# Rework of the first layer norm, of the up-projection's weight-sum and GELU scheduling, and of the last x1 transpose's position

A Trainium2 kernel in raw Bass, reviewed for correctness before it was run.

## The reference

~~~python
import jax
import jax.numpy as jnp
from jax import lax
import numpy as np
D_MODEL = 1024
BATCH = 1
SEQ = 1024
DEPTH = 1
HEAD_DIM = 64
BLOCK = 128
NEG_INF = -1e30
A_HEADS = 8
A_KV_HEADS = 2
A_WINDOW = 128
B_HEADS = 8
B_PATTERNS = ((128, 1), (512, 4), (2048, 16))
C_HEADS = 8
IDX_HEADS = 4
IDX_DIM = 64
TOPK_MAX = 256
D_HEADS = 8
N_BRANCH = 4
BRANCH_WIDTH = 8 * HEAD_DIM
N_ALIBI_HEADS = A_HEADS + B_HEADS + C_HEADS
D_FF = 2816
CONV_WIDTH = 3
LN_EPS = 1e-5
DEEPNORM_ALPHA = (2 * DEPTH) ** 0.25
DEEPNORM_BETA = (8 * DEPTH) ** -0.25
IN_SPLIT_SIZES = (
    A_HEADS * HEAD_DIM, A_KV_HEADS * HEAD_DIM, A_KV_HEADS * HEAD_DIM,
    B_HEADS * HEAD_DIM, B_HEADS * HEAD_DIM, B_HEADS * HEAD_DIM,
    C_HEADS * HEAD_DIM, HEAD_DIM, HEAD_DIM, IDX_HEADS * IDX_DIM, IDX_DIM, IDX_HEADS,
    D_HEADS * HEAD_DIM, D_HEADS * HEAD_DIM, D_HEADS * HEAD_DIM, D_HEADS,
)
IN_WIDTH = sum(IN_SPLIT_SIZES)
kernel_name = "hybrid_gated_parallel_mixer_deepnorm"
def layer_norm(x, g, b):
    xf = x.astype(jnp.float32)
    mu = jnp.mean(xf, axis=-1, keepdims=True)
    var = jnp.mean(jnp.square(xf - mu), axis=-1, keepdims=True)
    y = (xf - mu) * lax.rsqrt(var + LN_EPS) * g.astype(jnp.float32) + b.astype(jnp.float32)
    return y.astype(x.dtype)
def alibi_slopes():
    s = jnp.exp2(-8.0 * jnp.arange(1, N_ALIBI_HEADS + 1, dtype=jnp.float32) / N_ALIBI_HEADS)
    return s[0::3], s[1::3], s[2::3]
def banded_attention(q, k, v, slopes, max_dist, dist_scale, sinks=None):
    n, L, hq, hd = q.shape
    hkv = k.shape[2]
    g = hq // hkv
    nb = -(-L // BLOCK)
    pad = nb * BLOCK - L
    if pad:
        cfg = ((0, 0), (0, pad), (0, 0), (0, 0))
        q, k, v = jnp.pad(q, cfg), jnp.pad(k, cfg), jnp.pad(v, cfg)
    qb = q.reshape(n, nb, BLOCK, hkv, g, hd)
    kb = k.reshape(n, nb, BLOCK, hkv, hd)
    vb = v.reshape(n, nb, BLOCK, hkv, hd)
    kk = jnp.concatenate([jnp.concatenate([jnp.zeros_like(kb[:, :1]), kb[:, :-1]], axis=1), kb], axis=2)
    vv = jnp.concatenate([jnp.concatenate([jnp.zeros_like(vb[:, :1]), vb[:, :-1]], axis=1), vb], axis=2)
    s = jnp.einsum('nbqhgd,nbkhd->nbhgqk', qb, kk).astype(jnp.float32) * (hd ** -0.5)
    qi = jnp.arange(BLOCK)[:, None]
    ki = jnp.arange(2 * BLOCK)[None, :]
    dist = qi - ki + BLOCK
    first = (jnp.arange(nb) == 0)[:, None, None]
    valid = (dist >= 0) & (dist <= max_dist) & ~(first & (ki < BLOCK))
    s = s - slopes.reshape(hkv, g)[:, :, None, None] * (dist * dist_scale).astype(jnp.float32)
    s = jnp.where(valid[None, :, None, None], s, NEG_INF)
    m = jnp.max(s, axis=-1)
    if sinks is not None:
        sk = sinks.astype(jnp.float32).reshape(hkv, g)[:, :, None]
        m = jnp.maximum(m, sk)
    p = jnp.exp(s - m[..., None])
    l = jnp.sum(p, axis=-1)
    if sinks is not None:
        l = l + jnp.exp(sk - m)
    p = p / l[..., None]
    o = jnp.einsum('nbhgqk,nbkhd->nbqhgd', p.astype(v.dtype), vv).reshape(n, nb * BLOCK, hq, hd)[:, :L]
    m = m.transpose(0, 1, 4, 2, 3).reshape(n, nb * BLOCK, hq)[:, :L]
    l = l.transpose(0, 1, 4, 2, 3).reshape(n, nb * BLOCK, hq)[:, :L]
    return o, m, l
def dilated_attention(q, k, v, slopes):
    b, L, h, hd = q.shape
    outs, ms, ls = [], [], []
    for window, dil in B_PATTERNS:
        to_cls = lambda t: t.reshape(b, L // dil, dil, h, hd).transpose(0, 2, 1, 3, 4).reshape(b * dil, L // dil, h, hd)
        o, m, l = banded_attention(to_cls(q), to_cls(k), to_cls(v), slopes, window // dil, dil)
        outs.append(o.reshape(b, dil, L // dil, h, hd).transpose(0, 2, 1, 3, 4).reshape(b, L, h, hd))
        ms.append(m.reshape(b, dil, L // dil, h).transpose(0, 2, 1, 3).reshape(b, L, h))
        ls.append(l.reshape(b, dil, L // dil, h).transpose(0, 2, 1, 3).reshape(b, L, h))
    ms = jnp.stack(ms)
    w = jnp.stack(ls) * jnp.exp(ms - jnp.max(ms, axis=0, keepdims=True))
    o = jnp.sum(w[..., None] * jnp.stack(outs).astype(jnp.float32), axis=0) / jnp.sum(w, axis=0)[..., None]
    return o.astype(q.dtype)
def dsa_attention(q, k, v, iq, ik, iw, slopes, topk):
    b, L, h, hd = q.shape
    nb = L // BLOCK
    bidx = jnp.arange(b)[:, None, None]
    kpos = jnp.arange(L)
    def block(i):
        start = i * BLOCK
        qb = lax.dynamic_slice_in_dim(q, start, BLOCK, axis=1)
        iqb = lax.dynamic_slice_in_dim(iq, start, BLOCK, axis=1)
        iwb = lax.dynamic_slice_in_dim(iw, start, BLOCK, axis=1)
        qpos = start + jnp.arange(BLOCK)
        rel = jax.nn.relu(jnp.einsum('bqhd,bsd->bqhs', iqb, ik).astype(jnp.float32) * (IDX_DIM ** -0.5))
        score = jnp.einsum('bqh,bqhs->bqs', iwb.astype(jnp.float32), rel)
        score = jnp.where((kpos[None, :] <= qpos[:, None])[None], score, NEG_INF)
        _, idx = lax.top_k(score, topk)
        valid = idx <= qpos[None, :, None]
        kg = k[bidx, idx]
        vg = v[bidx, idx]
        s = jnp.einsum('bqhd,bqkd->bhqk', qb, kg).astype(jnp.float32) * (hd ** -0.5)
        dist = (qpos[None, :, None] - idx).astype(jnp.float32)
        s = s - slopes[None, :, None, None] * dist[:, None]
        s = jnp.where(valid[:, None], s, NEG_INF)
        p = jax.nn.softmax(s, axis=-1)
        return jnp.einsum('bhqk,bqkd->bqhd', p.astype(v.dtype), vg)
    o = lax.map(block, jnp.arange(nb))
    return o.transpose(1, 0, 2, 3, 4).reshape(b, L, h, hd)
def forgetting_attention(q, k, v, f_logit):
    b, L, h, hd = q.shape
    nb = L // BLOCK
    c = jnp.cumsum(jax.nn.log_sigmoid(f_logit.astype(jnp.float32)), axis=1).transpose(0, 2, 1)
    kpos = jnp.arange(L)
    def block(i):
        start = i * BLOCK
        qb = lax.dynamic_slice_in_dim(q, start, BLOCK, axis=1)
        cq = lax.dynamic_slice_in_dim(c, start, BLOCK, axis=2)
        qpos = start + jnp.arange(BLOCK)
        s = jnp.einsum('bqhd,bshd->bhqs', qb, k).astype(jnp.float32) * (hd ** -0.5)
        s = s + cq[..., None] - c[:, :, None, :]
        s = jnp.where((kpos[None, :] <= qpos[:, None])[None, None], s, NEG_INF)
        p = jax.nn.softmax(s, axis=-1)
        return jnp.einsum('bhqs,bshd->bqhd', p.astype(v.dtype), v)
    o = lax.map(block, jnp.arange(nb))
    return o.transpose(1, 0, 2, 3, 4).reshape(b, L, h, hd)
def token_mixer(x, w_in, b_forget, sinks, w_branch, w_gate, b_gate, w_out):
    b, L, _ = x.shape
    offsets = np.cumsum(IN_SPLIT_SIZES)[:-1].tolist()
    (aq, ak, av, bq, bk, bv, cq, ck, cv, ciq, cik, ciw, dq, dk, dv, df) = jnp.split(x @ w_in, offsets, axis=-1)
    heads = lambda t, n: t.reshape(b, L, n, HEAD_DIM)
    slopes_a, slopes_b, slopes_c = alibi_slopes()
    topk = min(TOPK_MAX, L // 4)
    o_a, _, _ = banded_attention(heads(aq, A_HEADS), heads(ak, A_KV_HEADS), heads(av, A_KV_HEADS),
                                 slopes_a, A_WINDOW - 1, 1, sinks)
    o_b = dilated_attention(heads(bq, B_HEADS), heads(bk, B_HEADS), heads(bv, B_HEADS), slopes_b)
    o_c = dsa_attention(heads(cq, C_HEADS), ck, cv, ciq.reshape(b, L, IDX_HEADS, IDX_DIM), cik, ciw,
                        slopes_c, topk)
    o_d = forgetting_attention(heads(dq, D_HEADS), heads(dk, D_HEADS), heads(dv, D_HEADS), df + b_forget)
    branches = jnp.stack([o.reshape(b, L, BRANCH_WIDTH) for o in (o_a, o_b, o_c, o_d)], axis=2)
    proj = jnp.einsum('bsnk,nkd->bsnd', branches, w_branch)
    gates = jax.nn.sigmoid(x @ w_gate + b_gate).reshape(b, L, N_BRANCH, D_MODEL)
    merged = jnp.sum(gates * proj, axis=2)
    return merged @ w_out
def conv_glu_ffn(x, w_up, w_ffn_gate, conv_w, conv_b, w_down):
    L = x.shape[1]
    a = x @ w_up
    ap = jnp.pad(a, ((0, 0), (CONV_WIDTH - 1, 0), (0, 0)))
    a = conv_b + sum(conv_w[j] * ap[:, j:j + L] for j in range(CONV_WIDTH))
    return (jax.nn.gelu(a) * (x @ w_ffn_gate)) @ w_down
def setup_inputs(seed: int = 0) -> dict:
    key = jax.random.key(seed)
    ks = jax.random.split(key, 17)
    nrm = lambda k, shape, scale: jax.random.normal(k, shape, jnp.float32) * scale
    return {
        "x": nrm(ks[0], (BATCH, SEQ, D_MODEL), 1.0),
        "w_in": nrm(ks[1], (DEPTH, D_MODEL, IN_WIDTH), D_MODEL ** -0.5),
        "b_forget": jnp.linspace(1.0, 6.0, D_HEADS, dtype=jnp.float32)[None] + nrm(ks[2], (DEPTH, D_HEADS), 0.1),
        "sinks": nrm(ks[3], (DEPTH, A_HEADS), 0.5),
        "w_branch": nrm(ks[4], (DEPTH, N_BRANCH, BRANCH_WIDTH, D_MODEL), BRANCH_WIDTH ** -0.5),
        "w_gate": nrm(ks[5], (DEPTH, D_MODEL, N_BRANCH * D_MODEL), D_MODEL ** -0.5),
        "b_gate": nrm(ks[6], (DEPTH, N_BRANCH * D_MODEL), 0.1),
        "w_out": nrm(ks[7], (DEPTH, D_MODEL, D_MODEL), DEEPNORM_BETA * D_MODEL ** -0.5),
        "ln1_g": 1.0 + nrm(ks[8], (DEPTH, D_MODEL), 0.02),
        "ln1_b": nrm(ks[9], (DEPTH, D_MODEL), 0.02),
        "w_up": nrm(ks[10], (DEPTH, D_MODEL, D_FF), D_MODEL ** -0.5),
        "w_ffn_gate": nrm(ks[11], (DEPTH, D_MODEL, D_FF), D_MODEL ** -0.5),
        "conv_w": nrm(ks[12], (DEPTH, CONV_WIDTH, D_FF), CONV_WIDTH ** -0.5),
        "conv_b": nrm(ks[13], (DEPTH, D_FF), 0.02),
        "w_down": nrm(ks[14], (DEPTH, D_FF, D_MODEL), DEEPNORM_BETA * D_FF ** -0.5),
        "ln2_g": 1.0 + nrm(ks[15], (DEPTH, D_MODEL), 0.02),
        "ln2_b": nrm(ks[16], (DEPTH, D_MODEL), 0.02),
    }
def reference(x, w_in, b_forget, sinks, w_branch, w_gate, b_gate, w_out, ln1_g, ln1_b,
              w_up, w_ffn_gate, conv_w, conv_b, w_down, ln2_g, ln2_b):
    for l in range(DEPTH):
        y = token_mixer(x, w_in[l], b_forget[l], sinks[l], w_branch[l], w_gate[l], b_gate[l], w_out[l])
        x = layer_norm(DEEPNORM_ALPHA * x + y, ln1_g[l], ln1_b[l])
        y = conv_glu_ffn(x, w_up[l], w_ffn_gate[l], conv_w[l], conv_b[l], w_down[l])
        x = layer_norm(DEEPNORM_ALPHA * x + y, ln2_g[l], ln2_b[l])
    return x
_drawn_inputs = setup_inputs
def setup_inputs(seed=0):
    import zlib
    import numpy as np
    out = dict(_drawn_inputs(seed))
    spreads = {}
    factors = {'sinks': 6.62,
     'b_gate': 7.101,
     'ln1_g': 2.854,
     'ln1_b': 2.708,
     'conv_b': 8.0,
     'ln2_g': 2.863,
     'ln2_b': 2.858}
    for name, (base, spread) in spreads.items():
        noise = np.random.default_rng([zlib.crc32(name.encode()), seed]).standard_normal(out[name].shape)
        drawn = base * np.exp(spread * noise) if base else spread * noise
        out[name] = jnp.asarray(drawn.astype(out[name].dtype))
    for name, factor in factors.items():
        out[name] = (out[name] * factor).astype(out[name].dtype)
    return out
~~~

## The kernel before

This version passed the check below.

Parts that the change does not touch are left out, as marked.

~~~python
import math
from contextlib import ExitStack
import numpy as np
import concourse.bass as bass
from concourse import mybir
F32 = mybir.dt.float32
F32R = mybir.dt.float32r
BF16 = mybir.dt.bfloat16
U32 = mybir.dt.uint32
U8 = mybir.dt.uint8
ALU = mybir.AluOpType
ACT = mybir.ActivationFunctionType
P = 128
D_MODEL = 1024
SEQ = 1024
NTOK = SEQ // P
NKT = D_MODEL // P
HALF = 512
HD = 64
HEADS = 8
BRANCH_WIDTH = HEADS * HD
IDX_HEADS = 4
TOPK = 256
D_FF = 2816
NFF = D_FF // P
NCONV = 3
H_SLOTS = 8
LN_EPS = 1e-5
ALPHA = 2.0 ** 0.25
HUGE = 1e30
A, B, C, D = range(4)
SPLITS = (512, 128, 128, 512, 512, 512, 512, 64, 64, 256, 64, 4, 512, 512, 512, 8)
(AQ, AK, AV, BQ, BK, BV, CQ, CK, CV, IQ, IK, IW, DQ, DK, DV, DF) = np.cumsum((0,) + SPLITS[:-1]).tolist()
IN_WIDTH = sum(SPLITS)
Q_COL = {A: AQ, B: BQ, C: CQ, D: DQ}
K_COL = {A: AK, B: BK, D: DK}
V_COL = {A: AV, B: BV, D: DV}
SLOPE = [2.0 ** (-8.0 * j / 24) for j in range(1, 25)]
SLOPES = {A: SLOPE[0::3], B: SLOPE[1::3], C: SLOPE[2::3]}
SCALE = HD ** -0.5
IW_ROW = HD + HEADS
DIST0 = SEQ - P
FIRST_TOPK = TOPK // P
SC_OFF = {}
SC_COLS = 0
# ... lines 46 to 48 left out
NSC = NTOK - FIRST_TOPK
PT_SLOTS = 3
PROB_SLOTS = 3
MERGE_PARTS = {B: (4, 14, 5, 4), A: (4, 12, 3, 2), C: (0, 0, 0, 0), D: (0, 0, 0, 0)}
BRANCH_ORDER = (B, A, C, D)
PAIRS = HEADS // 2
O_TILES = BRANCH_WIDTH // P
O_SPLITS = O_TILES * len(BRANCH_ORDER)
DOWN_SPLITS = O_SPLITS + NKT
# ... lines 58 to 65 left out
GROUPS = [(0, 0), (0, 1), (0, 2), (0, 3), (1, 2), (1, 1), (1, 3), (1, 0)]
NGROUPS = len(GROUPS)
UNIT_ORDER = [(e, 2 * m + w) for e, m in GROUPS for w in range(2)]
# ... lines 69 to 88 left out
BANK_OF = [sorted(set(_banks), key=_banks.index).index(g) for g in _banks]
BANK_EDGE = first_and_last(BANK_OF)
HEAD_EDGE = first_and_last([e for e, i in UNIT_ORDER])
# ... lines 92 to 152 left out
PLACE = {1: 0, 2: 0, 6: 1, 7: 1, 4: 1, 5: 2, 3: 2}
PRODUCTS = ([(0, 1), (1, 1), (0, 2), (1, 2)] + [(n, p) for n in range(2) for p in (6, 5, 7, 3, 4)]
            + [(n, p) for n in range(2, NFF) for p in (1, 6, 2, 5, 7, 3, 4)])
AT = {np_: q for q, np_ in enumerate(PRODUCTS)}
OP_SLOTS = 8
OP_EARLY = 4
OP_AHEAD = 6
SUM_OF = {5: 0, 6: 1, 7: 2, 3: 3}
COMBINED = {6: 1, 5: 2, 7: 3, 3: 4, 4: 5}
LAST = NFF - 1
T_MADE = {5: 1, 6: 2, 7: 3, 4: 4}
ROWS = [t + 4 * u for t in range(4) for u in range(2)]
def pieces(n, size=HALF):
    return [(s, min(size, n - s)) for s in range(0, n, size)]
def build_layer(nc, x, w_in, b_forget, sinks, w_branch, w_gate, b_gate, w_out, ln1_g, ln1_b,
                w_up, w_ffn_gate, conv_w, conv_b, w_down, ln2_g, ln2_b, out):
    STEPS = steps()
    ctx = ExitStack()
    def sem(name):
        return ctx.enter_context(nc.semaphore(name))
    def sb(name, shape, dt=F32, scope=ctx):
        return scope.enter_context(nc.sbuf_tensor(name, shape, dt))
    with ctx:
# ... lines 176 to 213 left out
        KB = 1024
# ... lines 215 to 238 left out
        pair = [ctx.enter_context(nc.psum_tensor(f"pair{k}", [P, 1024], F32)) for k in range(2)]
        chunk2 = ctx.enter_context(nc.psum_tensor("chunk2", [P, 1024], F32))
        obank2 = ctx.enter_context(nc.psum_tensor("obank2", [P, 1024], F32))
        chunk = [chunk2[:, 0:HALF], chunk2[:, HALF:1024]]
        obank = [obank2[:, 0:HALF], obank2[:, HALF:1024]]
        c_dram = nc.dram_tensor("c_forget", [HEADS, SEQ], F32, kind="Internal").ap()
        x1_dram = nc.dram_tensor("x1_rows", [SEQ, D_MODEL], F32, kind="Internal").ap()
        h_dram = nc.dram_tensor("hidden", [D_FF, SEQ], F32, kind="Internal").ap()
# ... lines 247 to 329 left out
        tile_released = []
        def ln_stat(t):
            return stat[:, 16 + 24 * (t % 2):40 + 24 * (t % 2)]
        def prob_slot(br, u):
# ... lines 334 to 442 left out
        def _(pe):
# ... lines 444 to 637 left out
            for at, step in enumerate(STEPS):
# ... lines 639 to 713 left out
                elif kind == "outproj":
                    for _k in range(4, NKT):
                        skip_wo_tile()
                    def turn_x1(row):
                        j, second = row // 2, row % 2
                        pe.wait_ge(x1_ready, row + 1)
                        if not second and j:
                            pe.wait_ge(turned_free, j)
# ... lines 722 to 736 left out
                                pe.wait_ge(split_done, merged + k + 1)
                                pe.wait_ge(hi_ready, wo_ready[k])
                                pe.wait_ge(lo_ready, wo_ready[k])
                            for m, (a, w) in enumerate(((act_hi, 0), (act_hi, 1), (act_lo, 0))):
                                for s in (0, HALF):
                                    last = nc.tensor.matmul(dst[:, s:s + HALF], a[:, k, t * P:(t + 1) * P],
                                                            wo_tile(w, k)[:, s:s + HALF],
                                                            start=(k == 0 and m == 0), stop=(k == NKT - 1 and m == 2))
                        last.then_inc(pair_full[(row + 1) % 2], 1)
                        if 1 <= row < NTOK - 1:
                            turn_x1(row - 1)
                    outproj_done.append((pair_full[0], tiles[0].n))
                    splits.next(NKT)
                elif kind == "up":
                    for q, (n, p) in enumerate(PRODUCTS):
                        if q == AT[1, 2]:
                            turn_x1(NTOK - 1)
                        if n == 0:
                            pe.wait_ge(*{1: (b_ready, 10), 2: (b_ready, 11), 3: (b_ready, 12), 6: (t_lo, 13),
                                         5: (t_lo, 14), 7: (t_lo, 15), 4: (t_lo, 16)}[p])
                        if q == 0:
                            pe.wait_ge(pair_free[1], tiles[1].n)
                        elif (n, p) == (0, 6):
                            pe.wait_ge(pair_free[0], tiles[0].n)
                        elif (n, p) == (0, 5):
                            pe.wait_ge(turned_free, 4)
                        if p == 1 and n >= 2:
                            pe.wait_ge(second_taken, n - 1)
                        elif p == 2:
                            pe.wait_ge(first_taken, n + 1)
                        elif p == 6 and n >= 2:
# ... lines 768 to 786 left out
                elif kind == "down":
                    for half in range(2):
# ... lines 789 to 793 left out
                        for t, k in order:
# ... lines 795 to 800 left out
                            if k == 0 and half == 0:
                                pe.wait_ge(*((second_taken, NFF), (turned_free, 4), (combined, 5 * LAST + COMBINED[3]),
                                             (combined, 5 * NFF))[t])
                            elif k == 0:
# ... lines 805 to 818 left out
        def _(sp):
# ... lines 820 to 842 left out
            def store_h(n):
                sp.wait_ge(h_ready, n + 1)
                sp.dma_start(h_dram[n * P:(n + 1) * P, :], gelu_s[:, n % 2, :]).then_inc(h_stored[n % 2], 16)
            def load_h(n):
                half, k = n // NFF, n % NFF
                if n >= H_SLOTS:
                    sp.wait_ge(split_done, DOWN_SPLITS + n - H_SLOTS + 1)
                sp.wait_ge(h_stored[k % 2], 16 * (k // 2 + 1))
                sp.dma_start(h_slot(n), h_dram[k * P:(k + 1) * P, half_cols(half)]
                             ).then_inc(h_loaded[n % H_SLOTS], 16)
# ... lines 853 to 863 left out
            for step in STEPS[3:]:
# ... lines 865 to 885 left out
                if step[0] == "outproj":
# ... lines 887 to 891 left out
                    for row, t in enumerate(ROWS):
                        if row == NTOK - 1:
                            sp.wait_ge(*outproj_done[0])
                            for n in range(2):
                                load_gate(n)
                        sp.wait_ge(x1_ready, row + 1)
                        sp.dma_start(x1_dram[t * P:(t + 1) * P, :], mid[:, row, :]).then_inc(x1_stored[row], 16)
                if step[0] == "up":
                    load_down(0)
                    load_down(1)
                    for n in range(NFF):
                        if n + 2 < NFF:
                            sp.wait_ge(op_lo, AT[n, 4] + 1)
                            load_up(n + 2)
                            load_gate(n + 2)
                        if n == LAST:
                            sp.wait_ge(product_done, AT[LAST, 5] + 1)
                            for m in range(H_SLOTS):
                                load_h(m)
                        else:
                            store_h(n)
                if step[0] == "down":
                    for n in range(2 * NFF):
# ... lines 915 to 918 left out
                        if n == 3:
                            store_h(LAST)
                        t = n - 4
                        if 0 <= t < NTOK:
                            sp.wait_ge(product_done, len(PRODUCTS))
                            sp.wait_ge(x1_stored[ROWS.index(t)], 16)
                            if t >= 6:
                                for k in range(2):
                                    sp.wait_ge(h_stored[k], 16 * (NFF // 2))
                            sp.dma_start(mid[:, t, :], x1_dram[t * P:(t + 1) * P, :]).then_inc(x_loaded[t], 16)
            for t in range(NTOK):
# ... lines 930 to 936 left out
        def _(act):
# ... lines 938 to 973 left out
                    n, p = PRODUCTS[q]
                    if p in (1, 2):
                        act.wait_ge(up_loaded[n % 2], 16 * (n // 2 + 1))
                    elif p == 4:
                        act.wait_ge(gate_loaded[n % 2], 16 * (n // 2 + 1))
                    else:
                        act.wait_ge(sums_made, 4 * n + SUM_OF[p] + 1)
                    if q >= OP_SLOTS:
                        act.wait_ge(product_done, q - OP_SLOTS + 1)
                    nc.scalar.activation(operand(q, 0), operand_source(n, p), ACT.Copy).then_inc(op_hi, 1)
            def take_first(n):
                act.wait_ge(product_done, AT[n, 1] + 1)
                if n >= 2:
                    act.wait_ge(combined, 5 * (n - 2) + COMBINED[4])
                nc.scalar.activation(first_s[:, n % 2, :], product_place(n, 1), ACT.Copy).then_inc(first_taken, 1)
            def split_down(n):
                act.wait_ge(dn_loaded[n % 2], 16 * (n // 2 + 1))
                if n >= 2:
                    act.wait_ge(*down_released(n - 2))
                nc.scalar.activation(dn_hi[:, n % 2, :], dn_raw[:, n % 2, :], ACT.Copy).then_inc(dn_hi_ready, 1)
            def ln_root(t):
                act.wait_ge(vec_part, vparts.next())
                part(ln_stat(t)[:, 4:5], ln_stat(t)[:, 3:4], ACT.Sqrt)
            def ln_normalise(t):
                act.wait_ge(vec_part, vparts.next())
                part(mid[:, t, :], mid[:, t, :], ACT.Identity, scale=ln_stat(t)[:, 2:3], bias=ln_stat(t)[:, 5:6])
            def layer_norm(t):
                ln_root(t)
                ln_normalise(t)
            def split_h(n):
                if n >= H_SLOTS:
# ... lines 1005 to 1096 left out
            for step in STEPS:
# ... lines 1098 to 1198 left out
                elif kind == "outproj":
# ... lines 1200 to 1204 left out
                    def x1_hi(row):
# ... lines 1206 to 1210 left out
                        if not second:
                            act.wait_ge(b_ready, 3 * j + 1)
                            if j:
                                act.wait_ge(t_lo, 4 * j)
                            nc.scalar.activation(t_sum[:, 0, :], chunk[0], ACT.Copy).then_inc(t_base, 1)
                        else:
                            if j == 0:
                                act.wait_ge(lo_ready, len(ring_list))
                            else:
                                act.wait_ge(t_lo, 4 * j)
                                act.wait_ge(x1_stored[row - 3], 16)
                                act.wait_ge(x1_stored[row - 2], 16)
                            for i, p in enumerate((6, 5, 7, 4)):
                                act.wait_ge(t_made, 4 * j + T_MADE[p])
                                nc.scalar.activation(token_block(p, 0, j), t_source(p, row), ACT.Copy
                                                     ).then_inc(t_hi, 1)
                    for row in range(NTOK):
                        tiles[(row + 1) % 2].next()
                        if row >= 1:
                            x1_hi(row - 1)
                        if row == NTOK - 1:
                            take_first(0)
                        layer_norm(row)
                        if row in (5, 6):
                            operands(2 * row - 9)
                    take_first(1)
                    operands(AT[0, 5])
                    x1_hi(NTOK - 1)
                elif kind == "up":
                    for q in range(2, len(PRODUCTS)):
                        n, p = PRODUCTS[q]
                        operands(q + OP_AHEAD)
                        if p == 1:
                            take_first(n)
                        elif p == 7:
                            act.wait_ge(product_done, AT[n, 2] + 1)
                            if n >= 1:
                                act.wait_ge(conv_done, n)
                            nc.scalar.activation(up_s[:, 0:HALF], product_place(n, 2), ACT.Copy
                                                 ).then_inc(second_taken, 1)
                        elif p == 3:
                            if n == LAST:
                                split_h(0)
                                split_h(1)
                            act.wait_ge(second_taken, n + 1)
                            act.wait_ge(combined, 5 * n + COMBINED[3])
                            if n >= 1:
                                act.wait_ge(h_ready, n)
                            nc.scalar.activation(conv_s[:, :], up_s[:, :], ACT.Identity, scale=convw[:, 2, n:n + 1],
                                                 bias=convb[:, n:n + 1]).then_inc(conv_set, 1)
                        elif p == 4:
                            if n == LAST:
                                split_h(2)
                                split_h(3)
                            act.wait_ge(conv_done, n + 1)
                            if n >= 2:
                                act.wait_ge(h_stored[n % 2], 16 * (n // 2))
                            elif n == 0:
                                act.wait_ge(t_lo, 16)
                                act.wait_ge(x1_stored[NTOK - 2], 16)
                                act.wait_ge(x1_stored[NTOK - 1], 16)
                            nc.scalar.activation(gelu_s[:, n % 2, :], conv_s[:, :], ACT.Gelu_apprx_tanh
                                                 ).then_inc(gelu_done, 1)
                        if (n, p) in ((LAST - 1, 6), (LAST - 1, 5)):
                            split_down(p == 5)
                elif kind == "down":
                    for n in range(4, H_SLOTS):
                        split_h(n)
                    act.wait_ge(h_ready, NFF)
                    act.dma_start(conv_s[:, :], ln2_g[0].partition_broadcast(P)).then_inc(ln_loaded, 16)
                    act.dma_start(up_s[:, :], ln2_b[0].partition_broadcast(P)).then_inc(ln_loaded, 16)
                    for n in range(2 * NFF):
                        if n + 2 < 2 * NFF:
                            split_down(n + 2)
                        if n + H_SLOTS < 2 * NFF:
                            split_h(n + H_SLOTS)
                        if NFF <= n < NFF + 4:
                            layer_norm(n - NFF)
                    for t in range(4, NTOK + 1):
                        if t < NTOK:
                            ln_root(t)
                        if t > 4:
                            ln_normalise(t - 1)
        @block.gpsimd
        def _(pool):
# ... lines 1296 to 1299 left out
            def split_weights(n=1):
                for _ in range(n):
# ... lines 1302 to 1304 left out
                    nc.gpsimd.tensor_tensor(split_into(1, g), w_raw[:, g % 2, 0:kt * cols],
                                            split_into(0, g).bitcast(F32),
                                            ALU.subtract).then_inc(lo_ready, 1)
            ops = Tally()
            def operands(last):
                while ops.n <= min(last, len(PRODUCTS) - 1):
                    q = ops.next() - 1
                    pool.wait_ge(op_hi, q + 1)
                    nc.gpsimd.tensor_tensor(operand(q, 1), operand_source(*PRODUCTS[q]), operand(q, 0).bitcast(F32),
                                            ALU.subtract).then_inc(op_lo, 1)
            def split_down(n):
                pool.wait_ge(dn_hi_ready, n + 1)
                nc.gpsimd.tensor_tensor(dn_lo[:, n % 2, :], dn_raw[:, n % 2, :], dn_hi[:, n % 2, :].bitcast(F32),
                                        ALU.subtract).then_inc(dn_lo_ready, 1)
            own(nc.gpsimd.memset(ident[:], 0.0))
            own(nc.gpsimd.affine_select(out=ident[:], in_=ident[:], compare_op=ALU.not_equal, fill=1.0,
# ... lines 1321 to 1334 left out
            pool.wait_ge(params_loaded, 32)
            nc.gpsimd.tensor_scalar(sink_neg[:], sink[:], -1.0, None, ALU.mult).then_inc(consts_ready, 1)
            def normalise(br, j):
                pool.wait_ge(rsum_ready, sums.next())
                for u in (2 * j, 2 * j + 1):
                    n = units_of(br, 0)[u][4]
                    nc.gpsimd.tensor_scalar(prob_slot(br, u)[:, 0:n], prob_slot(br, u)[:, 0:n],
                                            att_stat(3, u), 1.0, ALU.mult, ALU.mult).then_inc(prob_ready, 1)
            needed = 0
            for step in STEPS:
# ... lines 1345 to 1361 left out
                if step[0] == "outproj":
                    for j in range(4):
                        if j == 3:
                            operands(AT[0, 5])
                        for i, p in enumerate((6, 5, 7, 4)):
                            pool.wait_ge(t_hi, 4 * j + i + 1)
                            nc.gpsimd.tensor_tensor(token_block(p, 1, j), t_source(p, 2 * j + 1),
                                                    token_block(p, 0, j).bitcast(F32), ALU.subtract).then_inc(t_lo, 1)
                        if j >= 1:
                            operands(2 * j - 1)
# ... lines 1372 to 1384 left out
        def _(dve):
# ... lines 1386 to 1398 left out
            def chunk_in():
                c = chunks.next() - 1
                dve.wait_ge(chunk_full, c + 1)
                return chunk[c % 2]
            def act_wrote():
                dve.wait_ge(act_part, parts.next())
            def forget_sums():
                rows = slice(HD, HD + HEADS)
                z, az, ones = prob[rows, 1, :], prob[rows, 0, :], bias[rows, :]
                own(nc.vector.tensor_scalar(z, staged[rows, :], forget[rows, :], None, ALU.add))
                nc.vector.scalar_tensor_tensor(az, z, -1.0, z, ALU.mult, ALU.max).then_inc(vec_part, 1)
                own(nc.vector.memset(ones, 1.0))
                act_wrote()
                own(nc.vector.scalar_tensor_tensor(z, z, 0.0, az, ALU.min, ALU.subtract))
                nc.vector.tensor_tensor_scan(az, ones, z, 0.0, ALU.mult, ALU.add).then_inc(c_ready, 1)
            def topk_search():
                flip, low, cand, hit = (stat[:, 24 + 8 * k:24 + 8 * k + NSC].bitcast(U32) for k in range(4))
# ... lines 1416 to 1521 left out
            def inverse(br, j):
                dve.wait_ge(exp_done, exps_done.next())
                if br == A:
                    own(nc.vector.tensor_tensor(att_pair(1, j), att_pair(1, j), att_pair(2, j), ALU.add))
                nc.vector.reciprocal(att_pair(3, j), att_pair(1, j)).then_inc(rsum_ready, 1)
            def q_lo(br, pr, e, src, cols=slice(0, SEQ)):
                act_wrote()
# ... lines 1529 to 1566 left out
            def attention(br, pr):
                stream = chunk_stream(br)
                def pt(j, c):
# ... lines 1570 to 1573 left out
                    nc.vector.tensor_tensor(pt_lo[:, n % PT_SLOTS, 0:m], t[:, 0:m],
                                            pt_hi[:, n % PT_SLOTS, 0:m].bitcast(F32),
                                            ALU.subtract).then_inc(chunk_free, 1)
                def outputs(j):
                    e, m = GROUPS[j]
                    o = obanks.next() - 1
                    act_wrote()
                    nc.vector.tensor_tensor(o_t[e * HD:(e + 1) * HD, pr, m // 2 * HALF:(m // 2 + 1) * HALF],
                                            obank[o % 2][HD:P, :], o_top[0:HD, :], ALU.add).then_inc(obank_free, 1)
                if (br, pr) == (C, 0):
                    biased(br, pr, 0)
# ... lines 1585 to 1593 left out
                for g in range(len(stream) + 3):
# ... lines 1595 to 1620 left out
                    if g == len(stream) and pr == PAIRS - 1:
                        for k in range(2):
                            lo_part(o_lo[:, k, :], o_t[:, k, :], o_hi[:, k, :]).then_inc(split_done, 1)
                        act_wrote()
            def make_bias(br, pr, e):
                if br == B:
                    own(nc.vector.scalar_tensor_tensor(head_bias(B, e), dist[:], SLOPES[B][2 * pr + e],
                                                       mid[:, 1, :], ALU.mult, ALU.add))
                else:
                    own(nc.vector.tensor_scalar(head_bias(A, e), dist_a[:], SLOPES[A][2 * pr + e], None,
                                                ALU.mult))
            def v_lo():
                for c in range(2):
# ... lines 1634 to 1636 left out
            def lo_part(dst, src, hi, waits=1):
                for _ in range(waits):
                    act_wrote()
                return nc.vector.scalar_tensor_tensor(dst, src, 1.0, hi.bitcast(F32), ALU.mult, ALU.subtract)
            def ln_sums(t):
                z, st = mid[:, t, :], ln_stat(t)
                own(nc.vector.bn_stats(st[:, 8:14], z[:, 0:HALF]))
                own(nc.vector.bn_stats(st[:, 14:20], z[:, HALF:SEQ]))
                own(nc.vector.bn_aggr(st[:, 0:2], st[:, 8:20]))
                nc.vector.tensor_scalar(st[:, 3:4], st[:, 1:2], LN_EPS, None, ALU.add).then_inc(vec_part, 1)
            def ln_factors(t):
                st = ln_stat(t)
                act_wrote()
                own(nc.vector.reciprocal(st[:, 2:3], st[:, 4:5]))
                nc.vector.scalar_tensor_tensor(st[:, 5:6], st[:, 0:1], -1.0, st[:, 2:3],
                                               ALU.mult, ALU.mult).then_inc(vec_part, 1)
            def ln_scale(t, which):
                act_wrote()
                return nc.vector.scalar_tensor_tensor(mid[:, t, :], mid[:, t, :], 1.0, ln_gb[which][0][:, :],
                                                      ALU.mult, ALU.mult)
            def ln_shift(t, which):
                return nc.vector.scalar_tensor_tensor(mid[:, t, :], mid[:, t, :], 1.0, ln_gb[which][1][:, :],
                                                      ALU.mult, ALU.add)
            def layer_norm(t, which):
                ln_sums(t)
                ln_factors(t)
                own(ln_scale(t, which))
                return ln_shift(t, which)
            def split_h(n):
                lo_part(h_lo[:, n % H_SLOTS, :], h_slot(n), h_hi[:, n % H_SLOTS, :]).then_inc(split_done, 1)
            def minus(dst, a, b, op=ALU.subtract):
                return nc.vector.scalar_tensor_tensor(dst, a, 1.0, b, ALU.mult, op)
            summed = Tally()
            def weight_sums(last):
                while summed.n <= min(last, len(PRODUCTS) - 1):
                    q = summed.next() - 1
                    n, p = PRODUCTS[q]
                    if p not in (6, 7, 3):
                        continue
# ... lines 1676 to 1678 left out
                    if n >= 1:
                        dve.wait_ge(op_lo, AT[n - 1, {6: 5}.get(p, p)] + 1)
                    if p == 6:
                        if n >= 1:
                            dve.wait_ge(sums_made, 4 * n)
                        dve.wait_ge(up_loaded[n % 2], 16 * (n // 2 + 1))
                        dve.wait_ge(gate_loaded[n % 2], 16 * (n // 2 + 1))
                        minus(s5, b1, b2, ALU.add).then_inc(sums_made, 1)
                        dve.wait_ge(sums_made, 4 * n + 1)
                        minus(s6, s5, a1).then_inc(sums_made, 1)
# ... lines 1689 to 1703 left out
            for step in STEPS:
# ... lines 1705 to 1813 left out
                elif kind == "merge":
                    def gated(dt):
                        gate, tile = prob[:, dt % 2, :], branch_tile(dt)
                        src = pair_in(tile)
                        if step[2]:
                            nc.vector.tensor_tensor(mid[:, dt, :], src[:, :], gate, ALU.mult).then_inc(pair_free[tile], 1)
                        else:
                            own(nc.vector.tensor_tensor(gate, src[:, :], gate, ALU.mult))
                            nc.vector.scalar_tensor_tensor(mid[:, dt, :], mid[:, dt, :], 1.0, gate, ALU.mult, ALU.add
                                                           ).then_inc(pair_free[tile], 1)
                    for dt in range(NKT):
                        tiles[gate_tile(dt)].next()
                        act_wrote()
                        signal(gate_tile(dt)).then_inc(pair_free[gate_tile(dt)], 1)
                        if step[1] == D and dt == NKT - 1:
# ... lines 1829 to 1835 left out
                elif kind == "outproj":
                    for k in range(4, NKT):
                        lo_part(act_lo[:, k, :], mid[:, k, :], act_hi[:, k, :]).then_inc(split_done, 1)
                    def token_sums(row):
                        j = row // 2
                        c2, e1, e2 = chunk[1], obank[0], obank[1]
                        s6, s5, s7, s4 = (t_source(p, row) for p in (6, 5, 7, 4))
                        dve.wait_ge(x1_stored[row - 1], 16)
                        dve.wait_ge(turned, 2 * row + 2)
                        if j:
                            dve.wait_ge(t_lo, 4 * j)
                        dve.wait_ge(t_base, j + 1)
                        minus(s5, e1, s7).then_inc(t_made, 1)
                        act_wrote()
                        dve.wait_ge(t_made, 4 * j + 1)
                        minus(s6, e2, s5).then_inc(t_made, 1)
                        nc.vector.scalar_tensor_tensor(
                            token_block(3, 1, j), e2.rearrange("p (k t) -> p k t", k=4), 1.0,
                            token_block(3, 0, j).bitcast(F32), ALU.mult, ALU.subtract).then_inc(b_ready, 1)
                        dve.wait_ge(t_made, 4 * j + 2)
                        minus(s7, s6, s7).then_inc(t_made, 1)
# ... lines 1857 to 1863 left out
                        for c in range(2):
                            dve.wait_ge(turned, 2 * row + c + 1)
                            lo_part(token_block(1 + c, 1, row // 2), chunk[c].rearrange("p (k t) -> p k t", k=4),
                                    token_block(1 + c, 0, row // 2)).then_inc(b_ready, 1)
                    dve.wait_ge(ln_loaded, 32)
                    for row, t in enumerate(ROWS):
                        if row == NTOK - 1:
                            split_x1(row - 1)
                        src = pair_in((row + 1) % 2)
                        dve.wait_ge(x_loaded[t], 32)
                        nc.vector.scalar_tensor_tensor(mid[:, row, :], mid[:, row, :], ALPHA, src[:, :],
                                                       ALU.mult, ALU.add).then_inc(pair_free[(row + 1) % 2], 1)
                        if 1 <= row < NTOK - 1:
                            split_x1(row - 1)
                        dve.wait_ge(pair_free[(row + 1) % 2], tiles[(row + 1) % 2].n)
                        ln_sums(row)
                        ln_factors(row)
                        if row == NTOK - 1:
                            weight_sums(AT[0, 6])
                        own(ln_scale(row, 1))
                        ln_shift(row, 1).then_inc(x1_ready, 1)
                    split_x1(NTOK - 1)
                elif kind == "up":
                    def combine(n, p, dst, a, b, after=0):
                        dve.wait_ge(product_done, AT[n, p] + 1)
                        if after:
                            dve.wait_ge(combined, 5 * n + after)
                        minus(dst, a, b, ALU.add).then_inc(combined, 1)
                    def gated_h(n):
                        dve.wait_ge(gelu_done, n + 1)
                        dve.wait_ge(combined, 5 * n + COMBINED[4])
                        minus(gelu_s[:, n % 2, :], gelu_s[:, n % 2, :], gate_s[:, :], ALU.mult).then_inc(h_ready, 1)
                    for q in range(4, len(PRODUCTS)):
                        n, p = PRODUCTS[q]
                        first, place = first_s[:, n % 2, :], product_place(n, p)
                        weight_sums(q + OP_AHEAD + 1)
                        if p == 6:
                            if n == 1:
                                gated_h(0)
                            dve.wait_ge(first_taken, n + 1)
                            if n >= 1:
                                dve.wait_ge(conv_done, n)
                            combine(n, p, up_s[:, HALF:SEQ], first, place)
                        elif p == 1:
                            gated_h(n - 1)
                        elif p == 5:
                            if n >= 1:
                                dve.wait_ge(h_ready, n)
                            combine(n, p, gate_s[:, HALF:SEQ], first, place)
                        elif p == 7:
                            combine(n, p, gate_s[:, HALF:SEQ], gate_s[:, HALF:SEQ], place, COMBINED[5])
                        elif p == 3:
                            combine(n, p, up_s[:, HALF:SEQ], up_s[:, HALF:SEQ], place, COMBINED[6])
                            if n == LAST:
                                split_h(0)
                                split_h(1)
                        elif p == 4:
                            combine(n, p, gate_s[:, 0:HALF], first, place)
                            if n == LAST:
                                split_h(2)
                                split_h(3)
                            dve.wait_ge(conv_set, n + 1)
                            for back in (1, 2):
                                ins = nc.vector.scalar_tensor_tensor(
                                    conv_s[:, back:SEQ], up_s[:, 0:SEQ - back],
                                    convw[:, NCONV - 1 - back, n:n + 1], conv_s[:, back:SEQ], ALU.mult, ALU.add)
                                if back == 1:
                                    own(ins)
                            ins.then_inc(conv_done, 1)
                    gated_h(LAST)
                elif kind == "down":
                    def residual(t):
                        dve.wait_ge(x_loaded[t], 48)
                        dve.wait_ge(down_full[t % 4], t // 4 + 1)
                        nc.vector.scalar_tensor_tensor(mid[:, t, :], mid[:, t, :], ALPHA, down_banks[t % 4][:, :],
                                                       ALU.mult, ALU.add).then_inc(down_free[t % 4], 1)
                        dve.wait_ge(down_free[t % 4], t // 4 + 1)
                    for n in range(4, H_SLOTS):
                        split_h(n)
                    for n in range(2 * NFF):
                        if n == NFF - 1:
                            dve.wait_ge(ln_loaded, 64)
                            for t in range(4):
                                residual(t)
                        if n + H_SLOTS < 2 * NFF:
                            split_h(n + H_SLOTS)
                        if NFF <= n < NFF + 4:
                            layer_norm(n - NFF, 2).then_inc(out_ready, 1)
                    for t in range(4, NTOK + 2):
                        if t < NTOK:
                            residual(t)
                            ln_sums(t)
                        if 4 <= t - 1 < NTOK:
                            ln_factors(t - 1)
                        if 4 <= t - 2 < NTOK - 1:
                            ln_scale(t - 2, 2).then_inc(scaled, 1)
                    own(ln_scale(NTOK - 1, 2))
                    ln_shift(NTOK - 1, 2).then_inc(out_ready, 1)
def bank_closes(br, j, c):
    return BANK_EDGE[j][1] and c == len(group_chunks(br, j)) - 1
# ... lines 1964 to 1977 left out
_INS = ["x", "w_in", "b_forget", "sinks", "w_branch", "w_gate", "b_gate", "w_out", "ln1_g", "ln1_b",
        "w_up", "w_ffn_gate", "conv_w", "conv_b", "w_down", "ln2_g", "ln2_b"]
def kernel(**inputs):
# ... lines 1981 to 1984 left out
    for name in _INS:
        a = np.ascontiguousarray(inputs[name])
        arrays[f"in_{name}"] = a
        args.append(nc.dram_tensor(f"in_{name}", a.shape, mybir.dt.from_np(a.dtype), kind="ExternalInput").ap())
    args.append(nc.dram_tensor("layer_out", (1, SEQ, D_MODEL), F32, kind="ExternalOutput").ap())
# ... lines 1990 to 1993 left out
~~~

## The change

The change shortens the critical path from the output projection into the feed-forward part. The first layer norm now runs on the Vector engine, apart from the square root: it subtracts the mean and multiplies by the gain while the Scalar engine takes the root, then scales and adds the bias. The last x1 row is transposed one product earlier. The Vector engine combines a finished product before making further weight sums, and the GELU of one feed-forward block moves behind the next block's first product so that the Scalar engine does not stall on the convolution.

~~~diff
--- before.py
+++ after.py
@@ -748,9 +748,9 @@
                     outproj_done.append((pair_full[0], tiles[0].n))
                     splits.next(NKT)
                 elif kind == "up":
                     for q, (n, p) in enumerate(PRODUCTS):
-                        if q == AT[1, 2]:
+                        if q == AT[0, 2]:
                             turn_x1(NTOK - 1)
                         if n == 0:
                             pe.wait_ge(*{1: (b_ready, 10), 2: (b_ready, 11), 3: (b_ready, 12), 6: (t_lo, 13),
                                          5: (t_lo, 14), 7: (t_lo, 15), 4: (t_lo, 16)}[p])
@@ -985,8 +985,17 @@
                 act.wait_ge(product_done, AT[n, 1] + 1)
                 if n >= 2:
                     act.wait_ge(combined, 5 * (n - 2) + COMBINED[4])
                 nc.scalar.activation(first_s[:, n % 2, :], product_place(n, 1), ACT.Copy).then_inc(first_taken, 1)
+            def gelu(n):
+                act.wait_ge(conv_done, n + 1)
+                if n >= 2:
+                    act.wait_ge(h_stored[n % 2], 16 * (n // 2))
+                elif n == 0:
+                    act.wait_ge(t_lo, 16)
+                    act.wait_ge(x1_stored[NTOK - 2], 16)
+                    act.wait_ge(x1_stored[NTOK - 1], 16)
+                nc.scalar.activation(gelu_s[:, n % 2, :], conv_s[:, :], ACT.Gelu_apprx_tanh).then_inc(gelu_done, 1)
             def split_down(n):
                 act.wait_ge(dn_loaded[n % 2], 16 * (n // 2 + 1))
                 if n >= 2:
                     act.wait_ge(*down_released(n - 2))
@@ -1229,9 +1238,9 @@
                         if row >= 1:
                             x1_hi(row - 1)
                         if row == NTOK - 1:
                             take_first(0)
-                        layer_norm(row)
+                        ln_root(row)
                         if row in (5, 6):
                             operands(2 * row - 9)
                     take_first(1)
                     operands(AT[0, 5])
@@ -1241,8 +1250,9 @@
                         n, p = PRODUCTS[q]
                         operands(q + OP_AHEAD)
                         if p == 1:
                             take_first(n)
+                            gelu(n - 1)
                         elif p == 7:
                             act.wait_ge(product_done, AT[n, 2] + 1)
                             if n >= 1:
                                 act.wait_ge(conv_done, n)
@@ -1261,17 +1271,10 @@
                         elif p == 4:
                             if n == LAST:
                                 split_h(2)
                                 split_h(3)
-                            act.wait_ge(conv_done, n + 1)
-                            if n >= 2:
-                                act.wait_ge(h_stored[n % 2], 16 * (n // 2))
-                            elif n == 0:
-                                act.wait_ge(t_lo, 16)
-                                act.wait_ge(x1_stored[NTOK - 2], 16)
-                                act.wait_ge(x1_stored[NTOK - 1], 16)
-                            nc.scalar.activation(gelu_s[:, n % 2, :], conv_s[:, :], ACT.Gelu_apprx_tanh
-                                                 ).then_inc(gelu_done, 1)
+                            if n in (0, LAST):
+                                gelu(n)
                         if (n, p) in ((LAST - 1, 6), (LAST - 1, 5)):
                             split_down(p == 5)
                 elif kind == "down":
                     for n in range(4, H_SLOTS):
@@ -1656,8 +1659,17 @@
                                                       ALU.mult, ALU.mult)
             def ln_shift(t, which):
                 return nc.vector.scalar_tensor_tensor(mid[:, t, :], mid[:, t, :], 1.0, ln_gb[which][1][:, :],
                                                       ALU.mult, ALU.add)
+            def centred(t, which):
+                st = ln_stat(t)
+                ln_sums(t)
+                own(nc.vector.scalar_tensor_tensor(mid[:, t, :], mid[:, t, :], st[:, 0:1], ln_gb[which][0][:, :],
+                                                   ALU.subtract, ALU.mult))
+                act_wrote()
+                own(nc.vector.reciprocal(st[:, 2:3], st[:, 4:5]))
+                return nc.vector.scalar_tensor_tensor(mid[:, t, :], mid[:, t, :], st[:, 2:3], ln_gb[which][1][:, :],
+                                                      ALU.mult, ALU.add)
             def layer_norm(t, which):
                 ln_sums(t)
                 ln_factors(t)
                 own(ln_scale(t, which))
@@ -1875,15 +1887,12 @@
                                                        ALU.mult, ALU.add).then_inc(pair_free[(row + 1) % 2], 1)
                         if 1 <= row < NTOK - 1:
                             split_x1(row - 1)
                         dve.wait_ge(pair_free[(row + 1) % 2], tiles[(row + 1) % 2].n)
-                        ln_sums(row)
-                        ln_factors(row)
-                        if row == NTOK - 1:
-                            weight_sums(AT[0, 6])
-                        own(ln_scale(row, 1))
-                        ln_shift(row, 1).then_inc(x1_ready, 1)
+                        centred(row, 1).then_inc(x1_ready, 1)
+                    weight_sums(AT[0, 6])
                     split_x1(NTOK - 1)
+                    weight_sums(AT[0, 3])
                 elif kind == "up":
                     def combine(n, p, dst, a, b, after=0):
                         dve.wait_ge(product_done, AT[n, p] + 1)
                         if after:
@@ -1895,17 +1904,18 @@
                         minus(gelu_s[:, n % 2, :], gelu_s[:, n % 2, :], gate_s[:, :], ALU.mult).then_inc(h_ready, 1)
                     for q in range(4, len(PRODUCTS)):
                         n, p = PRODUCTS[q]
                         first, place = first_s[:, n % 2, :], product_place(n, p)
-                        weight_sums(q + OP_AHEAD + 1)
                         if p == 6:
-                            if n == 1:
-                                gated_h(0)
                             dve.wait_ge(first_taken, n + 1)
                             if n >= 1:
                                 dve.wait_ge(conv_done, n)
                             combine(n, p, up_s[:, HALF:SEQ], first, place)
+                            weight_sums(q + OP_AHEAD + 1)
+                            if n == 1:
+                                gated_h(0)
                         elif p == 1:
+                            weight_sums(q + OP_AHEAD + 1)
                             gated_h(n - 1)
                         elif p == 5:
                             if n >= 1:
                                 dve.wait_ge(h_ready, n)
@@ -1929,8 +1939,9 @@
                                     convw[:, NCONV - 1 - back, n:n + 1], conv_s[:, back:SEQ], ALU.mult, ALU.add)
                                 if back == 1:
                                     own(ins)
                             ins.then_inc(conv_done, 1)
+                        weight_sums(q + OP_AHEAD + 1)
                     gated_h(LAST)
                 elif kind == "down":
                     def residual(t):
                         dve.wait_ge(x_loaded[t], 48)
~~~

## The check

The check is the build for the chip, then a run in the instruction-level simulator with its race detector on. The run must end, and the outputs must be finite and agree with the reference within bounds. The ways it can end:

A. it passes
B. a data race: two accesses to the same memory (SBUF, PSUM or DRAM) that nothing orders, a PSUM bank conflict among them
C. a semaphore race: a wait that different increments can meet, or an increment or clear that is not ordered with a wait and can change what the wait sees
D. deadlock or hang: instructions wait on each other for ever, whether the build finds the cycle, the simulator stops, or the run times out
E. NaN or inf turns up in an output or on the way
F. wrong values: finite, but they differ from the reference by more than the check allows
G. a read of memory that was never written or still holds another tile's data, or an access out of bounds
H. the build refuses the kernel: no space, an operand or instruction that the hardware rules do not allow, or a check of the builder such as low-precision accumulation
I. the chip stops the program with an error

## The review, before the run

**Layer norm handshakes.** The Scalar engine now does one `part` and one `vec_part` wait per row in `ln_root`. `centred` does one `vec_part` increment (in `ln_sums`) and one `act_wrote`. The old code had two of each, so counts still match. The order also matches: `x1_hi(row - 1)` precedes `ln_root(row)`, and `split_x1(row - 1)` precedes `centred(row)`. The down phase still pairs two with two.

**Layer norm data.** The values are `(z - mean) * g`, then `* rstd + b`, which is correct. The mean is behind `own(bn_aggr)`, the in-place write of `mid` is under `own`, and the reciprocal is under `own` after the root. `st[:, 2:3]` is rewritten two rows later. Its last read signals `x1_ready`, which the PE waits for before the transposes that `split_x1` awaits through `turned`.

**`turn_x1(NTOK - 1)` at q = 2.** It waits for `x1_ready` 8, which needs `ln_root(7)`. That follows `take_first(0)`, which needs only product q = 0. Product 0 needs `b_ready` 10 from `split_x1(6)`, issued before `centred(7)`. No cycle. `token_sums` shows odd rows landing in the `obank` pair, while products 0 to 3 appear to use `pair[1]`.

**First weight sums.** `operands(AT[0, 5])` needs `sums_made` 2. `weight_sums(AT[0, 6])` comes before `split_x1(7)`, so the Scalar engine reaches `x1_hi(7)`. `weight_sums(AT[0, 3])` covers what `operands(8)` needs at loop q = 2.

**Weight sums after the combine.** At loop q the Scalar engine needs sums through q + 6, which the Vector engine has made by the end of its loop q - 1. Each Vector loop was checked for a wait on a later Scalar loop:
- (n,6) needs `first_taken`, from (n,1).
- (n,4) needs `conv_set`, from (n,3).
- (n,1) needs `gelu_done` n, made in the Scalar engine's own (n,1), and its sums come first.
- At q = 3, `operands(9)` needs the (1,6) sum, made after `combine(0,6)`; that needs product 4, whose operand was ready before the loop.
- The (2,6) sum at q = 8 needs `op_lo` 11 and `load_up(2)`. SP issues that load after `op_lo` 9 and before `store_h(0)`.

**GELU count.** `gelu(0)` and `gelu(LAST)` run at p = 4; `gelu(1)` to `gelu(20)` run at (n,1) for n = 2 to 21. That is 22 calls in order.

**GELU buffers.** `conv_s` is next written at (n,3), after `h_ready` n, which implies `gelu(n - 1)` finished. The `gelu_s` slot is protected by `h_stored[n % 2]` at `16 * (n // 2)`. SP reaches `store_h(n - 2)` without needing `gelu(n)`. `gelu(0)` keeps its waits on `t_lo` and `x1_stored`.

**`gated_h(0)`.** It now follows `combine(1,6)`, which writes only `up_s`, after `conv_done` 1. `gate_s` is rewritten at (1,5), after `h_ready` 1. The Scalar engine's `h_ready` 1 wait at (1,3) is still met.

**Tail.** `split_h` order at `LAST` is unchanged. SP's `load_h` needs `store_h(20)`, hence `gelu(20)` at (21,1), which precedes the Scalar engine's `split_h(0)`.

**Least trusted place.** It is `combine(0,6)` into `up_s[:, HALF:SEQ]`. Formerly `weight_sums(11)` ran first and its wait for `op_lo` 7 implied `t_lo` 16, because Pool finishes the token splits before operand 6. Now only `t_lo` 13 is implied, through the product. If `up_s` shared bytes with `t_sum`, Pool could still be reading them. The allocation is not shown. However, `gelu_s`, which evidently lies over the last `mid` rows, has an explicit `t_lo` wait, and no first write of `up_s` has one. That suggests no such sharing.

Chances: A 81%, B 8%, C 1%, D 5%, E 1%, F 2%, G 1%, H 1%, I 0%.

Forecast: A

## The result

The version passed the check. It also gave the right result on a Trainium2 chip.

## Which parts matter

Each of these was run through the same check:

- the change without its part at lines 1245 to 1273 (from `elif p == 7:`) of the kernel before: passed the check
- the change without its part at lines 1879 to 1902 (from `ln_sums(row)`) of the kernel before: deadlocked ("DeadlockException: Deadlock detected! / simulate(): machine quiescent with 59 timeline(s) still parked — deadlock: /   core 0 I-13052: parked on SemWait { wait: SyncWait { sync_type: semaphore, id: 116, ant_name: Some("x1_ready"), wait_mode: sem_ge_imm, wait_value: Some(1), wait_reg: None }, receive_overhead_ns: 0 }")

## Why

**Layer norm handshake: decided by a run.** Each row of the output projection now takes one round trip. `ln_sums` on the Vector engine ends in `.then_inc(vec_part, 1)`. `ln_root(row)` on the Scalar engine waits for that and writes the root. `act_wrote()` in `centred` waits for that write. The old row took two trips: `ln_factors` and `ln_scale` each wait for the Scalar engine, and `ln_normalise` gave the second write.

The run without the part at lines 1879 to 1902 puts back the old Vector half, along with the old `weight_sums` and `gated_h(0)` calls in those lines. It pairs one Scalar write with two Vector waits, and it deadlocked. In code order for row 0:
- The Vector engine stops at the `act_wrote()` inside `ln_scale(0, 1)`, ahead of `ln_shift(0, 1).then_inc(x1_ready, 1)` and of `split_x1(0)`.
- The Scalar engine has passed `ln_root(0)` and stands in `x1_hi(0)`, ahead of `ln_root(1)`. The printed wait there is `act.wait_ge(b_ready, 3 * j + 1)`, which is 1.
- The first `b_ready` comes from splitting row 0, later in the Vector engine's own code, and needs transposes behind `pe.wait_ge(x1_ready, row + 1)`.

So the Vector engine waits for a Scalar write, and the Scalar engine waits for work that lies behind the Vector engine's wait. Anything that waits for `x1_ready` 1 parks, as the message shows. The message does not say which engine it names, and the lines of `x1_hi` before that wait are left out.

**Data inside `centred`.** The mean, the in-place product and the reciprocal are each behind `own(...)`. The Trainium skill's VectorE page says that a per-partition statistic used by the next Vector instruction is read stale if nothing waits. Dropping `own` from the reciprocal would open that hazard (not run). The body of `own` is left out.

**`turn_x1(NTOK - 1)` at q = 2.** It waits for `x1_ready` 8, which needs `ln_root(NTOK - 1)`. In Scalar code order that follows `take_first(0)`, which needs product 0, already issued. Placed before product 0, the transpose would close a cycle (not run).

**First weight sums.** `operands(AT[0, 5])` on the Scalar engine precedes `x1_hi(NTOK - 1)` and needs `sums_made` 2. On the Vector engine `weight_sums(AT[0, 6])` precedes `split_x1(NTOK - 1)`. In the opposite order each engine would wait for the other, on the reading that the `act_wrote()` in `token_sums` takes its write from `x1_hi` (not run).

**Sums after the combine.** The Scalar engine at q takes operands through q + 6. From q = 5 on, the Vector engine has made sums through q + 6 by the end of its trip q - 1, from `weight_sums(q + OP_AHEAD + 1)`. At q = 3 and 4 the (1,6) sum comes from the Vector engine's trip 4, its first, after the combine of (0,6). For example, q = 9 needs the (2,6) sum at product 15, made at the end of q = 8.

**GELU move.** The version without its Scalar part also passed, so either position passes the check with the new Vector order. In the new position there are 22 calls in order: `gelu(0)` and `gelu(LAST)` at p = 4, and `gelu(1)` to `gelu(20)` at (2,1) to (21,1). `conv_s` is written again at (n,3) only after `act.wait_ge(h_ready, n)`, which follows the GELU of n - 1.

**Not settled.** The storage layout is left out, so why the first write of `up_s` meets no other use is not shown. The race detector's silence and the right values speak for it. The moved transpose and the moved sums had no run of their own.

## On a chip

A simulator pass alone leaves open whether the version gives the right values on a Trainium2 chip. Here the stated result says the version also gave the right values on a Trainium2 chip, so that is answered for what was run. Nothing shown says whether it became faster.

## The review in hindsight

The forecast was right. The step that decided it was counting the handshake: "`centred` does one `vec_part` increment (in `ln_sums`) and one `act_wrote`. The old code had two of each, so counts still match." The run without the Vector half, which put back a few other lines too, bears out that the counts must match, since one write against two waits stops at row 0. The 22 GELU calls were also counted correctly, and the run with the old GELU position shows that this part was not critical.

One argument is weak. For sharing between `up_s` and `t_sum` the review leaned on "no first write of `up_s` has one", meaning a `t_lo` wait. In the kernel before, that order could come without an explicit wait. The review itself found it for the upper half through `op_lo` 7. The lower half is written at (0,7), after `operands(12)`, whose (1,3) sum waits for `op_lo` 8, which again follows the last token split. So a missing explicit wait does not show that the two are apart. The left-out allocation would settle it; the pass with the race detector on closes the question of a race for this kernel.

## What to carry to other kernels

When a step moves from one engine to another, count the handshake on both sides over one trip, and change both halves together: here the one-sided version deadlocked on the first row. When a wait or a sum is moved, place it in each engine's code order and check that what it needs does not lie, in the other engine's code order, behind a wait that this engine meets only later. A per-partition statistic used by the very next Vector instruction was measured stale without a wait, as the skill's VectorE page states, so check that such a read waits for its write.
